# A change to a kernel

A Trainium2 kernel in raw Bass. Each change is traced through the code before it is run; then its result is given, and at the end why.

## The inputs

From the reference program:

~~~python
D_MODEL = 2048
BATCH = 1
SEQ = 512
DEPTH = 1
MIX_W = D_MODEL
ATT_W = MIX_W // 2
HEAD_DIM = 128
N_ATT_HEADS = ATT_W // HEAD_DIM
CONV_W = MIX_W // 4
CONV_TAPS = 3
POOL_W = MIX_W - ATT_W - CONV_W
POOL_WINDOWS = (2, 4, 8, 16)
POOL_GROUP = POOL_W // len(POOL_WINDOWS)
Q_BLOCK = 128
LN_EPS = 1e-5
DEEPNORM_ALPHA = (2 * DEPTH) ** 0.25
DEEPNORM_BETA = (8 * DEPTH) ** -0.25
IN_WIDTHS = (ATT_W, ATT_W, ATT_W, ATT_W, N_ATT_HEADS,
             CONV_W, CONV_W, CONV_W, CONV_W, POOL_W, POOL_W)
IN_W = sum(IN_WIDTHS)
IN_SPLITS = tuple(sum(IN_WIDTHS[:i + 1]) for i in range(len(IN_WIDTHS) - 1))
CHUNK = 64
D_MIX = D_MODEL
ATTN_WIDTH = D_MIX // 2
SSD_WIDTH = D_MIX - ATTN_WIDTH
ATTN_HEAD_DIM = 128
ATTN_Q_HEADS = ATTN_WIDTH // ATTN_HEAD_DIM
ATTN_KV_HEADS = 2
ROPE_THETA = 500000.0
ROPE_PARTIAL_DIV = 4
IDX_HEADS = 16
IDX_HEAD_DIM = 64
IDX_TOPK_MAX = 256
SSD_HEAD_DIM = 64
SSD_HEADS = SSD_WIDTH // SSD_HEAD_DIM
SSD_GROUPS = 4
SSD_STATE = 128
SSD_CONV = 4
def setup_inputs(seed=0):
    out = dict(first_inputs(seed))
    for name, value in second_inputs(seed + 1).items():
        if name != "x":
            out[name + "_2"] = value
    return out
def setup_inputs(seed=0):
    import zlib
    import numpy as np
    out = dict(_drawn_inputs(seed))
    spreads = {}
    factors = {'pool_scale': 4.027, 'conv_b_2': 8.0, 'd_skip_2': 2.692, 'ln_b_2': 5.569}
    for name, (base, spread) in spreads.items():
        noise = np.random.default_rng([zlib.crc32(name.encode()), seed]).standard_normal(out[name].shape)
        drawn = base * np.exp(spread * noise) if base else spread * noise
        out[name] = __import__('jax').numpy.asarray(drawn.astype(out[name].dtype))
    for name, factor in factors.items():
        out[name] = (out[name] * factor).astype(out[name].dtype)
    return out
~~~

## The kernel

This version passes the check below. Parts that the changes do not touch are left out, as marked.

~~~python
from contextlib import ExitStack, contextmanager
import concourse.bass as bass
from concourse import mybir
import numpy as np
P = 128
S = 512
D = 2048
QB = S // P
KT = D // P
UNIT = 1024
UK = UNIT // P
HEADS = 8
SSD_HEADS = 16
GROUPS = 4
# ... lines 15 to 28 left out
T_IDX = T_SSD + 6 * GROUPS
# ... lines 30 to 50 left out
        self.eng, self.sem, self.n, self.off = eng, sem, 0, 0
# ... lines 52 to 70 left out
def block_kernel(nc, x_t, x_rows, w_fg, stream, params, pool_w, ln1, ln2, rope_idx, rope_qk, out):
    fp32, fp32r = mybir.dt.float32, mybir.dt.float32r
    ACT, ALU, AX = mybir.ActivationFunctionType, mybir.AluOpType, mybir.AxisListType.X
    MULT, ADD, SUB, MIN, MAX = ALU.mult, ALU.add, ALU.subtract, ALU.min, ALU.max
    h_rows = nc.dram_tensor("h_rows", [S, D], fp32, kind="Internal").ap()
    decay_dram = nc.dram_tensor("decay_dram", [2 * SSD_HEADS, S], fp32, kind="Internal").ap()
    cum_dram = nc.dram_tensor("cum_dram", [HEADS, S], fp32, kind="Internal").ap()
    with ExitStack() as ctx:
        def sb(name, shape, dt=fp32):
            return ctx.enter_context(nc.sbuf_tensor(name, shape, dt))
        def sem(name):
            return ctx.enter_context(nc.semaphore(name))
        planes_hi = sb("planes_hi", [P, KT, S], fp32r)
        planes_lo = sb("planes_lo", [P, KT, S], fp32r)
        feats = sb("feats", [P, KT, S])
        raw_at = nc.sbuf_base
        raw = sb("raw", [P, 4, UNIT])
        w_hi = sb("w_hi", [P, 4, UNIT], fp32r)
        w_lo = sb("w_lo", [P, 4, UNIT], fp32r)
        kT_at = nc.sbuf_base
        kT = sb("kT", [P, 2, S])
        vN_at = nc.sbuf_base
        vN = sb("vN", [P, 2, QB, P])
        qT_at = nc.sbuf_base
        qT = sb("qT", [P, S])
# ... lines 96 to 105 stand in the diff
        ident = sb("ident", [P, P])
# ... lines 107 to 112 stand in the diff
        dtN = sb("dtN", [P, QB, 16])
        wN = sb("wN", [P, QB, 16])
        ecumN = sb("ecumN", [P, QB, 16])
        widxN = sb("widxN", [P, QB, 16])
        chunk_decay = sb("chunk_decay", [P, QB, 16])
        nmax = sb("nmax", [P, QB])
        rowsum = sb("rowsum", [P, QB])
        rinv = sb("rinv", [P, QB])
        stats = sb("stats", [P, QB, 4, 6])
        mv = sb("mv", [P, QB, 2])
        rstd = sb("rstd", [P, QB, 2])
        top8 = sb("top8", [P, QB, 8])
        ea = sb("ea", [SSD_HEADS, 1])
        table_of = sb("table_of", [P, 1])
        late_hi = [nc.alloc_sbuf_tensor_at("late_hi0", [P, UNIT], fp32r, offset=kT_at),
                   nc.alloc_sbuf_tensor_at("late_hi1", [P, UNIT], fp32r, offset=vN_at)]
        late_lo = [[nc.alloc_sbuf_tensor_at(f"late_lo{blk}{i}", [P, UNIT], fp32r, offset=a + i * 4 * UNIT)
                    for i in range(2)] for blk, a in ((0, qT_at), (1, raw_at + 2 * 4 * UNIT))]
        causal = rope_q[:, 1, :]
        cum_rows = rope_q[:, 0, :]
        poolw = probsT[:, 0, :].rearrange("p (g d) -> p g d", g=4)
        gamma = probsT[:, :, :].rearrange("p a b -> p (a b)")
# ... lines 135 to 147 left out
        def row(r):
            return feats[:, 4 * r:4 * r + 4, :].rearrange("p a b -> p (a b)")
        def half_row(r, i):
            return row(r)[:, HALF * i:HALF * i + HALF]
        def norm_part(r, i):
            return row(r)[:, NORM_CUTS[r][i]:NORM_CUTS[r][i + 1]]
# ... lines 154 to 158 left out
        LB = [rope_q[:, 0, :], rope_q[:, 1, :], vN[:, 0, :, :].rearrange("p j n -> p (j n)"), gate[:, :]]
        EB = [probsT[:, 3, :], qT[:, :], kT[:, 0, :], kT[:, 1, :]]
        SQ = [tmp[:, :], probsT[:, 2, :]]
# ... lines 162 to 164 left out
        banks = [ctx.enter_context(nc.psum_tensor(f"bank{i}", [P, S], fp32)) for i in range(8)]
        ACC, B, O, M = banks[0:2], banks[2:6], banks[6], banks[7]
        SETS = [B, [ACC[1], ACC[0], O, M]]
        BACK_SETS = [SETS, SETS[::-1]]
        TURNED = [B, [ACC[1], ACC[0], B[0], B[1]], [B[2], B[3], O, B[0]], [M, B[1], B[2], B[3]]]
        SCORES = [[B[1], B[2], B[3]], [B[0], O, M]]
# ... lines 171 to 179 left out
        fg_loaded, fg_zeroed = sem("fg_loaded"), sem("fg_zeroed")
        first_hi, first_ready = sem("first_hi"), sem("first_ready")
        half_loaded, warm_set = sem("half_loaded"), sem("warm_set")
        par_loaded, poolw_loaded = sem("par_loaded"), sem("poolw_loaded")
        rope_i_loaded, rope_q_loaded = sem("rope_i_loaded"), sem("rope_q_loaded")
        consts, waits_passed = sem("consts"), sem("waits_passed")
        plane_hi, planes_ready = sem("plane_hi"), sem("planes_ready")
        act_steps, dve_steps, pool_steps = sem("act_steps"), sem("dve_steps"), sem("pool_steps")
        fg_turn = sem("fg_turn")
        cum_ready, cum_turned = sem("cum_ready"), sem("cum_turned")
        cum_stored, cum_loaded = sem("cum_stored"), sem("cum_loaded")
        scores_done, logits_ready = sem("scores_done"), sem("logits_ready")
        probs_ready, probs_scaled = sem("probs_ready"), sem("probs_scaled")
        probs_turned, probsT_ready, pv_done = sem("probs_turned"), sem("probsT_ready"), sem("pv_done")
        feat_done = sem("feat_done")
        v_turned, v_ready = sem("v_turned"), sem("v_ready")
        pool_in, pool_done = sem("pool_in"), sem("pool_done")
        resid_loaded = [sem("resid_loaded0"), sem("resid_loaded1")]
        ln_loaded, rows_taken = sem("ln_loaded"), sem("rows_taken")
        var_ready, root_ready, rstd_ready = sem("var_ready"), sem("root_ready"), sem("rstd_ready")
        rows_scaled = sem("rows_scaled")
        rest_normed, rows_summed = sem("rest_normed"), sem("rows_summed")
# ... lines 202 to 208 stand in the diff
        relu_done = sem("relu_done")
        keys_found, keys_taken = sem("keys_found"), sem("keys_taken")
        k_shuffled, k_roped, q_roped = sem("k_shuffled"), sem("k_roped"), sem("q_roped")
# ... lines 212 to 217 stand in the diff
            return VEC_STEPS * g + r + (5 if g < GROUPS - 1 else 4)
        def carried(g):
            return VEC_STEPS * g + (4 if g < GROUPS - 1 else 8)
        def squared(g):
            return MM_STEPS * (g + 1) + (4 if g < GROUPS - 1 else 0)
        block = ctx.enter_context(nc.Block())
        @block.sync
        def _(sp):
            def load(m, s):
                sp.dma_start(raw[:, s, :], stream[at(4 * m + s - 2), :, :].rearrange("u p n -> p (u n)"))\
                    .then_inc(raw_loaded[s], 16)
            def load_x(c):
                k0, k1 = X_CUTS[c]
                sp.dma_start(feats[:, k0:k1, :], x_t[:, k0:k1, :]).then_inc(x_loaded[c], 16)
            sp.dma_start(raw[:, 2, 0:S], stream[0:1, :, 0:S].rearrange("u p n -> p (u n)")).then_inc(half_loaded, 16)
            load_x(1)
            load_x(2)
            sp.dma_start(raw[:, 2, S:UNIT], stream[0:1, :, S:UNIT].rearrange("u p n -> p (u n)")).then_inc(raw_loaded[2], 16)
            load_x(3)
            load_x(4)
            load(0, 3)
            for c in range(5, len(X_CUTS)):
                load_x(c)
            load(1, 0)
            load(1, 1)
            sp.wait_ge(first_ready, 3)
            load(1, 2)
            sp.wait_ge(first_ready, 4)
            load(1, 3)
            def load_next(m, s):
                sp.wait_ge(lo_ready, 4 * m + s - 7)
                load(m, s)
# ... lines 250 to 256 stand in the diff
                for s in range(4):
                    load_next(m, s)
            load_next(m_misc, 0)
            load_next(m_misc, 1)
            for s in (2, 3):
                sp.wait_ge(lo_ready, end_value(0, s + 2))
                load(m_misc, s)
            with sp.Fori(m_misc + 1, m0 + 2) as m:
                for s in range(4):
                    load_next(m, s)
            for g in range(GROUPS):
                for u in range(12):
                    if u == 2 * p0:
                        if g:
                            sp.wait_ge(ssd_mm, MM_STEPS * (g - 1) + 9)
                        else:
                            sp.wait_ge(decay_kept, 32)
                        load_decay(g, 0, LB)
                    load_next(m0 + 2 + 3 * g + u // 4, u % 4)
                    if u == 2 * p0:
                        load_decay(g, 1, EB)
            with sp.Fori(m0 + 2 + 3 * GROUPS, ROUNDS) as m:
                for s in range(4):
                    load_next(m, s)
            sp.wait_ge(rows_stored, STORED[1])
        @block.gpsimd
        def _(pool):
# ... lines 284 to 297 left out
            nc.gpsimd.memset(ones[:, :], 1.0).then_inc(consts, 1)
# ... lines 299 to 337 left out
        def _(pe):
            def mm(o, a, b, start=True, stop=True):
                return nc.tensor.matmul(o, a, b, start=start, stop=stop)
# ... lines 341 to 343 left out
            def project_first():
                pe.wait_ge(first_ready, 2)
                for e in range(KT):
# ... lines 347 to 351 left out
                    mm(M[:, :], fg_w[:, e, :], planes_hi[:, e, :], e == 0, False)
                    fg_last = mm(M[:, :], fg_w[:, e, :], planes_lo[:, e, :], False, e == KT - 1)
                    if k == UK - 1:
                        fg_last.then_inc(unit_used, 1)
                    mm(ACC[1][:, :], hi, planes_hi[:, e, :], e == 0, False)
                    mm(ACC[1][:, :], hi, planes_lo[:, e, :], False, False)
                    last = mm(ACC[1][:, :], lo, planes_hi[:, e, :], False, e == KT - 1)
                last.then_inc(unit_used, 2)
            def project(tile, acc_before, planes_cut=None, after={}):
# ... lines 361 to 363 left out
                for u in range(2):
                    s = 2 * p + u
                    pe.wait_ge(lo_ready, 4 * m + s - 3)
                    for k in range(UK):
# ... lines 368 to 371 left out
                        mm(ACC[p][:, :], hi, planes_hi[:, e, :], e == 0, False)
                        mm(ACC[p][:, :], hi, planes_lo[:, e, :], False, False)
                        last = mm(ACC[p][:, :], lo, planes_hi[:, e, :], False, e == KT - 1)
# ... lines 375 to 378 left out
            def project_half(tile, half, acc_before=None, after_unit={}):
# ... lines 380 to 383 left out
                for u in range(2):
# ... lines 385 to 387 left out
                    for k in range(UK):
# ... lines 389 to 392 left out
                        mm(ACC[p][:, tokens], hi, planes_hi[:, e, tokens], e == 0, False)
                        mm(ACC[p][:, tokens], hi, planes_lo[:, e, tokens], False, False)
                        last = mm(ACC[p][:, tokens], lo, planes_hi[:, e, tokens], False, e == KT - 1)
# ... lines 396 to 399 left out
            def head_scores(g):
                for i in range(QB):
                    n = P * (i + 1)
                    mm(B[i][:, 0:n], qT[:, P * i:n], kT[:, g, 0:n]).then_inc(scores_done, 1)
# ... lines 404 to 409 left out
            def head_pv(a, g, dst=O):
                pe.wait_ge(probsT_ready, a + 1)
                for j in range(QB):
                    last = mm(dst[:, P * j:S], vN[:, g, j, :], probsT[:, j, P * j:S], j == 0, j == QB - 1)
# ... lines 414 to 418 left out
            def turn_head_v(h):
                pe.wait_ge(acc_taken, T_HEAD1 + 4 * h + 3)
                turn_v(M, vT)
# ... lines 422 to 435 left out
            for _ in range(14):
                mm(O[:, 0:P], blank, blank)
# ... lines 438 to 464 left out
            def pool_window(g):
                pe.wait_ge(pool_in, 4 - g)
                mm(O[:, :], poolw[:, g, :], tmp[:, :]).then_inc(pool_done, 1)
# ... lines 468 to 472 left out
            def back_products(blk, db, n, s, k, r, end):
# ... lines 474 to 478 left out
                mm(o, planes_hi[:, e, rows], hi, n == 0, False)
                mm(o, planes_hi[:, e, rows], lo, False, False)
                return mm(o, planes_lo[:, e, rows], hi, False, end)
            def project_back(blk, first, after_unit, after_row_block):
# ... lines 483 to 499 left out
                for r in range(QB):
                    for v in ROW_UNITS[blk]:
# ... lines 502 to 509 left out
                        elif v == ROW_UNITS[blk][-1]:
# ... lines 511 to 540 left out
            def prepare():
                pe.wait_ge(prep_turn, 5)
                srcs = [cumT[:, :]] + [bias[0:SSD_HEADS, k, :] for k in range(4)]
                for k, src in enumerate(srcs):
                    for i in range(QB):
                        c = 64 * k + 16 * i
                        last = turn(M[:, c:c + 16], src[:, P * i:P * i + P])
                last.then_inc(prep_turned, 1)
            def spread_decay():
                pe.wait_ge(prep_ready, 1)
                mm(O[:, 0:64], last_row[:, :], ecumN[:, :, :].rearrange("p c h -> p (c h)")).then_inc(decay_spread, 1)
            def idx_scores(t, i):
                pe.wait_ge(idx_roped, t + 1)
                if t == 0 and i == 1:
                    pe.wait_ge(ssd_vec, carried(GROUPS - 1))
                elif t <= NARROW:
                    pe.wait_ge(relu_done, 6 * t + 2 * (i - 1))
                elif t == NARROW + 1:
                    pe.wait_ge(relu_done, 6 * t)
                else:
                    pe.wait_ge(relu_done, 6 * (t - 1) + 2 * i)
                n = P * (i + 1)
                for half in range(2):
# ... lines 564 to 570 stand in the diff
                for t, places in ((first, (1, 4, 7)), (second, (9, 12, 14))):
                    if t is not None:
                        for i, e in enumerate(places):
                            after[e] = lambda t=t, i=i + 1: idx_scores(t, i)
                return after
            def ssd_tile(n):
                after = {6 * GROUPS + 4: idx_between(0, 1), 6 * GROUPS + 5: idx_between(2, 3)}.get(n, {})
                project(tile_at(T_SSD, n), T_SSD + n - SK - 1, after=after)
            def ssd_turn(g):
                xbc = XBC[g % 2]
                pe.wait_ge(silu_done, 4 * g + 4)
                for c in range(QB):
                    chunk = slice(P * c, P * c + P)
                    last = mm(B[0][:, chunk], xbc[:, 0, chunk], xbc[:, 1, chunk])
# ... lines 585 to 591 stand in the diff
                    last.then_inc(ssd_mm, 1)
            def ssd_states(g):
                pe.wait_ge(ssd_vec, VEC_STEPS * g + 3)
                for c in range(QB - 1):
                    dst = (B[3] if c < 2 else O)[:, 256 * (c % 2):256 * (c % 2) + 256]
                    last = mm(dst, vT[:, P * c:P * c + P], states[:, c, :])
                last.then_inc(ssd_mm, 1)
            def ssd_heads(g, pair):
                pe.wait_ge(ssd_vec, VEC_STEPS * g + 10 + 2 * pair)
                dst = B[1 + pair]
                for c in range(QB):
                    chunk = slice(P * c, P * c + P)
                    for half in range(2):
                        r, lanes = 2 * pair + half, slice(64 * half, 64 * half + 64)
                        mm(dst[lanes, chunk], xdt[:, c, 64 * r:64 * r + 64], LB[r][:, chunk], True, c == 0)
                    for half in range(2 if c else 0):
                        r, lanes = 2 * pair + half, slice(64 * half, 64 * half + 64)
                        last = mm(dst[lanes, chunk], states[:, c, 64 * r:64 * r + 64], EB[r][:, chunk], False, True)
                        if c == QB - 1:
# ... lines 611 to 627 stand in the diff
                    spread_decay()
                ssd_tile(6 * it + 3)
                ssd_tile(6 * it + 4)
                if g >= 0:
                    ssd_heads(g, 0)
                ssd_tile(6 * it + 5)
                if g >= 0:
                    ssd_heads(g, 1)
                if it < GROUPS:
                    ssd_turn(it)
            project(tile_at(T_IDX, 6), T_IDX + 6 - SK - 1, after=idx_between(None, 4))
            ssd_squares(GROUPS - 1)
            project(tile_at(T_IDX, 7), T_IDX + 7 - SK - 1, after=idx_between(5, 6))
            project(tile_at(T_KV, 0), T_KV - SK - 1, after=idx_between(None, 7))
            for t in range(1, 4):
                project(tile_at(T_KV, t), T_KV + t - SK - 1)
            project(tile_at(T_HEAD2, 0), T_HEAD2 - SK - 1)
            pe.wait_ge(relu_done, 48)
            pe.wait_ge(acc_taken, T_KV + 4 - SK)
            turn_v(O, feats[:, 2, :])
            turn_v(M, feats[:, 3, :])
            project(tile_at(T_HEAD2, 1), T_HEAD2 - SK)
# ... lines 650 to 668 left out
        def _(act):
            step = Steps(act, act_steps)
            def signal(ins, s, value):
                ins.then_inc(s, 1)
                act.wait_ge(s, value)
# ... lines 674 to 701 left out
            def load_table(func):
                step(nc.scalar.activation(table_of[:, :], ones[:, 0:1], func))
            def head_exps(a):
                for i in range(QB):
                    n = P * (i + 1)
                    act.wait_ge(logits_ready, 4 * a + i + 1)
                    signal(nc.scalar.activation(probs[:, i, 0:n], probs[:, i, 0:n], ACT.Exp, bias=nmax[:, i:i + 1],
                                                scale=-1.0, accum_out=rowsum[:, i:i + 1]),
                           probs_ready, 4 * a + i + 1)
            def load_cum_row(a):
                act.dma_start(cum_rows, cum_dram[a:a + 1, :].to_broadcast([P, S])).then_inc(cum_loaded, 16)
# ... lines 713 to 741 left out
            signal(nc.scalar.activation(xs, M[0:HEADS, :], ACT.Identity,
                                        bias=par[0:HEADS, PC["b_f"]:PC["b_f"] + 1]), acc_taken, 1)
            act.wait_ge(fg_turn, 1)
            step(nc.scalar.activation(ls, ls, ACT.Exp))
# ... lines 746 to 762 left out
            load_table(ACT.Exp)
            for h in range(1, HEADS):
# ... lines 765 to 775 left out
                load_table(ACT.Exp)
# ... lines 777 to 806 left out
            def back_and_norm(blk, first, rows_in, after_cut):
# ... lines 808 to 825 left out
                if blk:
                    for db in range(4):
                        cols = slice(S * db, S * db + S)
                        act.dma_start(gamma1[db][:, :], ln1[0:1, cols].to_broadcast([P, S])).then_inc(ln1_loaded[db], 16)
                        act.dma_start(beta1[db][:, :], ln1[1:2, cols].to_broadcast([P, S])).then_inc(ln1_loaded[db], 16)
                    act.dma_start(gamma, ln2[0:1, :].to_broadcast([P, D])).then_inc(ln_loaded, 16)
                    act.dma_start(beta, ln2[1:2, :].to_broadcast([P, D])).then_inc(ln_loaded, 16)
# ... lines 833 to 872 left out
                def store_z(r):
                    act.wait_ge(rest_scaled, r + 1)
                    act.dma_start(h_rows[P * r:P * r + P, :], row(r)).then_inc(rows_stored, 16)
# ... lines 876 to 908 left out
            step(nc.scalar.activation(ea[:, :], par[0:SSD_HEADS, PC["a_log"]:PC["a_log"] + 1], ACT.Exp))
            act.wait_ge(prep_turn, 1)
            step(nc.scalar.activation(R[1], R[1], ACT.Exp))
            signal(nc.scalar.activation(R[1], R[1], ACT.Ln, bias=1.0), prep_turn, 2)
            turn_round(tile_at(T_SSD, 0))
            load_table(ACT.Exp)
            act.wait_ge(prep_turn, 3)
            step(nc.scalar.activation(R[1], R[1], ACT.Exp))
            signal(nc.scalar.activation(R[2], cumT[:, :], ACT.Exp), prep_turn, 4)
            act.dma_start(decay_dram[0:SSD_HEADS, :], cumT[:, :]).then_inc(decay_kept, 16)
            act.dma_start(decay_dram[SSD_HEADS:2 * SSD_HEADS, :], R[2]).then_inc(decay_kept, 16)
            def ssd_silu(it, k):
                act.wait_ge(acc_taken, T_SSD - SK + 6 * it + k + 1)
                xbc = XBC[it % 2][:, k, :]
                signal(nc.scalar.activation(xbc, xbc, ACT.Silu), silu_done, 4 * it + k + 1)
            def ssd_tile(it, k):
                n = 6 * it + k
                m, p = tile_at(T_SSD, n)
                if it == GROUPS and k >= 4:
                    idx_tile((m, p), 2 * k - 8, 2 * k - 7)
                elif n:
                    round_unit(m + 1, 2 * p)
# ... lines 931 to 936 stand in the diff
                    if k == 0:
                        act.wait_ge(feat_done, 16 + 2 * (it - 1))
                    take((m, p), QI[k], T_SSD - SK + n + 1)
                elif k >= 4:
                    if it >= 2:
                        act.wait_ge(feat_done, 16 + 2 * (it - 1))
                    if it == 1:
                        act.wait_ge(rows_stored, STORED[0])
                    act.wait_ge(acc_taken, T_SSD - SK + n)
# ... lines 946 to 955 stand in the diff
                for i in range(1, QB):
                    for half in range(2):
                        n = 6 * t + 2 * i - 1 + half
                        act.wait_ge(idx_scored, n)
                        if t == NARROW:
                            act.wait_ge(idx_summed, 6 * t)
                        elif n > 2:
                            act.wait_ge(idx_summed, n - 6 if t > NARROW else n - 2)
                        w = P * (i + 1)
                        signal(nc.scalar.activation(relu_of(t, i, half)[:, 0:w], scores_of(t, i, half)[:, 0:w], ACT.Relu),
                               relu_done, n)
            def idx_tile(tile, first=None, second=None):
                m, p = tile
                if first is not None:
                    relu_scores(first)
                round_unit(m + 1, 2 * p)
                if second is not None:
                    relu_scores(second)
                round_unit(m + 1, 2 * p + 1)
            for it in range(GROUPS + 1):
                for k in range(6):
                    ssd_tile(it, k)
# ... lines 978 to 984 stand in the diff
            idx_tile(t, None, 4)
            take(t, QI[6], T_IDX - SK + 7)
            ssd_root(GROUPS - 1)
            t = tile_at(T_IDX, 7)
            idx_tile(t, 5, 6)
            take(t, QI[7], T_IDX - SK + 8)
            act.dma_start(rope_q[:, :, :], rope_qk).then_inc(rope_q_loaded, 16)
            act.wait_ge(feat_done, 16 + 2 * GROUPS)
            for k, dst in enumerate((kT[:, 0, :], kT[:, 1, :], feats[:, 2, :], feats[:, 3, :])):
                t = tile_at(T_KV, k)
                if k == 0:
                    idx_tile(t, None, 7)
                else:
                    turn_round(t)
                take(t, dst, T_KV - SK + k + 1)
            t = tile_at(T_HEAD2, 0)
            turn_round(t)
            act.wait_ge(idx_summed, 48)
            take(t, tmp[:, :], T_HEAD2 - SK + 1)
            for g, src in ((0, O), (1, M)):
                act.wait_ge(v_turned, HEADS + 1 + g)
# ... lines 1006 to 1010 left out
            load_table(ACT.Exp)
            def head_tiles2(h):
# ... lines 1013 to 1025 left out
                act.wait_ge(feat_done, 16 + 2 * GROUPS + h)
                take_gate(t, T_HEAD2 - SK + 2 * h + 2)
                load_table(ACT.Exp)
# ... lines 1029 to 1033 left out
        def _(dve):
            V = nc.vector
            step = Steps(dve, dve_steps)
            def signal(ins, s, value):
                ins.then_inc(s, 1)
                dve.wait_ge(s, value)
# ... lines 1040 to 1083 left out
            def take_v(g, count):
                dve.wait_ge(v_turned, count)
                signal(V.tensor_copy(vN[:, g, :, :].rearrange("p j n -> p (j n)"), M[:, :]), v_ready, count)
# ... lines 1087 to 1106 left out
            step(V.tensor_copy(fg_low, M[32:32 + HEADS, :]))
# ... lines 1108 to 1144 left out
            bufs = [flat[:, 0:16 + S], flat[:, 16 + S:2 * (16 + S)]]
            for b in bufs:
                step(V.memset(b[:, 0:16], 0.0))
            for n, g in enumerate((3, 2, 1, 0)):
# ... lines 1149 to 1153 left out
                for lev in range(g + 1):
                    dst = bufs[lev % 2]
# ... lines 1156 to 1165 left out
            def back_and_norm(blk, first):
# ... lines 1167 to 1208 left out
                def finish_resid(db):
                    dve.wait_ge(resid_loaded[db % 2], 16 * (2 * blk + db // 2 + 1))
                    if blk:
                        x = resid[db % 2][:, :, :]
                        dve.wait_ge(ln1_loaded[db], 32)
                        step(V.tensor_mul(x, x, gamma1[db][:, :].unsqueeze(1).to_broadcast([P, QB, S])))
                        step(V.tensor_add(x, x, beta1[db][:, :].unsqueeze(1).to_broadcast([P, QB, S])))
# ... lines 1216 to 1226 left out
                    row_done(1)
                    scales(1)
                    scale_rest(1)
                    cut_turned(0)
                    scale_turned(1)
                    row_done(2)
                    scales(2)
                    scale_rest(2)
                    cut_turned(1)
                    row_done(3)
                    cut_turned(2, [0])
                    scales(3)
                    scale_rest(3)
                    scale_turned(2)
                    cut_turned(2, [1, 2, 3])
                    scale_turned(3)
                    cut_turned(3)
                else:
                    dve.wait_ge(ln_loaded, 32)
                    for r in range(QB):
                        row_done(r)
# ... lines 1248 to 1253 stand in the diff
                step(V.stream_shuffle(scratch[0:lanes, :], src[0:lanes, :], mask))
                step(V.tensor_mul(scratch[0:lanes, :], scratch[0:lanes, :], table[0:lanes, 1, :]))
                step(V.tensor_mul(dst[0:lanes, :], src[0:lanes, :], table[0:lanes, 0, :]))
                ins = V.tensor_add(dst[0:lanes, :], dst[0:lanes, :], scratch[0:lanes, :])
                if ins_signal is None:
                    step(ins)
                else:
                    signal(ins, ins_signal, value)
            swap8 = [i + 8 if i < 8 else i - 8 if i < 16 else i for i in range(32)]
            swap16 = [(i + 16) % 32 for i in range(32)]
            R = [bias[0:SSD_HEADS, k, :] for k in range(4)]
            misc, rates = ACC[T_MISC % 2], B[0][0:SSD_HEADS, :]
            dve.wait_ge(unit_used, 2 * T_MISC + 2)
            step(V.tensor_scalar(R[0], misc[64:80, :], par[0:SSD_HEADS, PC["dt_bias"]:PC["dt_bias"] + 1], None, ADD))
            signal(stt(R[1], R[0], -1.0, R[0], MULT, MIN), prep_turn, 1)
            step(V.tensor_scalar(R[3], misc[96:112, :], W_IDX_SCALE, None, MULT))
            signal(V.tensor_copy(k_idx[0:64, :], misc[0:64, :]), acc_taken, T_MISC - SK + 1)
            step(V.memset(R[2], 1.0))
            dve.wait_ge(prep_turn, 2)
            step(stt(R[0], R[0], 0.0, R[1], MAX, ADD))
            step(V.tensor_scalar(rates, R[0], ea[:, 0:1], -1.0, MULT, MULT))
# ... lines 1275 to 1286 left out
            def take_prepared():
                dve.wait_ge(prep_turned, 1)
                for k, dst in enumerate((cumN, dtN, wN, ecumN, widxN)):
                    ins = V.tensor_copy(dst[:, :, :], M[:, 64 * k:64 * k + 64].rearrange("p (c h) -> p c h", c=QB))
# ... lines 1291 to 1297 left out
            def conv_tile(n):
                it, k = divmod(n, 6)
                if it == GROUPS:
                    dve.wait_ge(acc_taken, T_SSD - SK + n + 1)
                    rope(QI[k], QI[k], P, rope_i, swap8, idx_roped, k + 1, padded[:, 16:16 + S])
                    return
                dve.wait_ge(unit_used, 2 * (T_SSD + n) + 2)
                dve.wait_ge(acc_taken, T_SSD - SK + n)
                src, dst, ch = ACC[(T_SSD + n) % 2], XBC[it % 2][:, k, :], 4 * it + k
                step(V.tensor_scalar(dst, src[:, :], col("conv_w2", 4 * ch + 3), col("conv_b2", ch), MULT, ADD))
                for back in (1, 2, 3):
                    ins = stt(dst[:, back:S], src[:, 0:S - back], col("conv_w2", 4 * ch + 3 - back), dst[:, back:S], MULT, ADD)
                    if back < 3:
                        step(ins)
                    else:
                        signal(ins, acc_taken, T_SSD - SK + n + 1)
            def ssd_rows(g):
                vv0 = VEC_STEPS * g
                dve.wait_ge(ssd_mm, turned(g, 2))
                signal(V.tensor_copy(vT[:, :], B[3][:, :]), ssd_vec, vv0 + 1)
                for t, src in ((0, O), (1, M)):
                    dve.wait_ge(ssd_mm, turned(g, 3 + t))
                    for col_of, dst in ((dtN, xdt), (wN, states)):
                        for h in range(2):
                            d = dst[:, :, P * t + 64 * h:P * t + 64 * h + 64]
                            x = src[:, :].rearrange("p (c f) -> p c f", c=QB)[:, :, 64 * h:64 * h + 64]
                            ins = V.tensor_mul(d, x, col_of[:, :, at(4 * g + 2 * t + h)].to_broadcast([P, QB, 64]))
                            if col_of is wN and h:
                                signal(ins, ssd_vec, vv0 + 2 + t)
# ... lines 1327 to 1333 stand in the diff
                    if c < QB - 1:
                        step(ins)
# ... lines 1336 to 1342 stand in the diff
            def ssd_carry(g):
                dve.wait_ge(ssd_mm, MM_STEPS * g + 5)
                step(V.tensor_copy(states[:, 1, :], B[3][:, 0:256]))
                for c in (1, 2):
                    new, old = states[:, c + 1, :], states[:, c, :]
                    dec = chunk_decay[:, c, at(4 * g, 4)].unsqueeze(2).to_broadcast([P, 4, 64])
                    step(V.tensor_mul(new.rearrange("p (h f) -> p h f", h=4), old.rearrange("p (h f) -> p h f", h=4), dec))
                    ins = V.tensor_add(new, new, (B[3][:, 256:512] if c == 1 else O[:, 0:256]))
                    if c == 1:
                        step(ins)
                    else:
                        signal(ins, ssd_vec, carried(g))
            def ssd_gated(g):
                dve.wait_ge(ssd_mm, MM_STEPS * g + 9)
                dve.wait_ge(acc_taken, T_SSD - SK + 6 * g + 6)
                for t in range(2):
                    sq, z = SQ[t], Z[g % 2][t]
# ... lines 1360 to 1368 stand in the diff
            def sum_scores(t):
                for i in range(1, QB):
                    for half in range(2):
                        n = 6 * t + 2 * i - 1 + half
                        w = P * (i + 1)
                        dve.wait_ge(relu_done, n)
                        relu, wi = relu_of(t, i, half)[:, 0:w], widxN[:, i, 2 * t + half:2 * t + half + 1]
                        if t == 0 and half == 0:
                            ins = V.tensor_scalar(bias[:, i, 0:w], relu, wi, None, MULT)
                        else:
                            ins = stt(bias[:, i, 0:w], relu, wi, bias[:, i, 0:w], MULT, ADD)
                        signal(ins, idx_summed, n)
            def rope_q_idx(t):
                dve.wait_ge(acc_taken, T_IDX - SK + t + 1)
                rope(QI[t], QI[t], P, rope_i, swap8, idx_roped, t + 1, padded[:, 16:16 + S])
            conv_tile(0)
            take_prepared()
            conv_tile(1)
            conv_tile(2)
            take_decay()
            conv_tile(3)
            for it in range(1, GROUPS + 1):
                g = it - 1
                if it >= 2:
                    ssd_gated(it - 2)
                ssd_rows(g)
                scores = B[0][:, :].rearrange("p (c n) -> p c n", c=QB)
                step(V.tensor_mul(scores, scores, upper[:, :].unsqueeze(1).to_broadcast([P, QB, P])))
                if it == 1:
                    dve.wait_ge(rows_stored, STORED[0])
                if it < GROUPS:
                    conv_tile(6 * it)
                else:
                    for r in range(4):
# ... lines 1403 to 1411 stand in the diff
                        segments(g, r)
                if it == 1:
                    dve.wait_ge(rope_i_loaded, 16)
                    rope(k_idx, k_idx, 64, rope_i, swap8, None, 0, bias[:, 0, :])
                    step(V.tensor_copy(k_idx[64:128, :], k_idx[0:64, :]))
                if it < GROUPS:
                    conv_tile(6 * it + 2)
                operands(g, 0, 9)
                operands(g, 1, 10)
                if it < GROUPS:
                    conv_tile(6 * it + 3)
# ... lines 1423 to 1430 stand in the diff
            sum_scores(2)
            sum_scores(3)
            ssd_gated(GROUPS - 1)
            rope_q_idx(5)
            sum_scores(4)
            rope_q_idx(6)
            sum_scores(5)
            ssd_normed(GROUPS - 1)
            sum_scores(6)
            rope_q_idx(7)
            sum_scores(7)
            for i in range(1, QB):
                step(V.memset(bias[0:64, i, P * i + 64:P * i + P], INADMISSIBLE))
            def shuffle_k(g):
                dve.wait_ge(acc_taken, T_KV - SK + 1 + g)
                signal(V.stream_shuffle((vT, gT)[g][:, :], kT[:, g, :], swap16), k_shuffled, g + 1)
            def rope_head(h):
                dve.wait_ge(acc_taken, T_HEAD2 - SK + 2 * h + 1)
                rope(qT, tmp, P, rope_q, swap16, q_roped, h + 1, padded[:, 16:16 + S])
            for r in range(TOPK // 8):
                if r in (2, 5):
                    waited()
# ... lines 1453 to 1517 left out
def kernel(**inputs):
# ... lines 1519 to 1535 left out
    for g in range(GROUPS):
# ... lines 1537 to 1579 left out
~~~

## The check

Each version is built for the chip and then run in the instruction-level simulator with its race detector on. The run must end, and the outputs must be finite and agree with the reference within bounds. A version can fail by a data race, a semaphore race, a deadlock, NaN or inf, wrong values, a read of memory that it has not written, or a refusal by the build. The simulator fills memory that was never written with NaN and refuses most reads of bytes that still belong to an earlier tile.

## Change 1, to the kernel above

~~~diff
--- before.py
+++ after.py
@@ -96,10 +96,12 @@
         vT = sb("vT", [P, S])
         gT = sb("gT", [P, S])
         gate = sb("gate", [P, S])
+        tmp_at = nc.sbuf_base
         tmp = sb("tmp", [P, S])
         padded = sb("padded", [P, 16 + S])
         bias = sb("bias", [P, QB, S])
         probs = sb("probs", [P, QB, S])
+        probsT_at = nc.sbuf_base
         probsT = sb("probsT", [P, QB, S])
         wide = sb("wide", [P, D])
         rope_q = sb("rope_q", [P, 2, S])
@@ -107,6 +109,9 @@
         upper = sb("upper", [P, P])
         last_row = sb("last_row", [P, P])
         ones = sb("ones", [P, P])
+        ones_r = sb("ones_r", [P, P], fp32r)
+        sq_hi = nc.alloc_sbuf_tensor_at("sq_hi", [P, S], fp32r, offset=probsT_at + 2 * 4 * S)
+        sq_lo = nc.alloc_sbuf_tensor_at("sq_lo", [P, S], fp32r, offset=tmp_at)
         par = sb("par", [P, NPAR])
         cumT = sb("cumT", [SSD_HEADS, S])
         cumN = sb("cumN", [P, QB, 16])
@@ -202,7 +207,7 @@
         rows_turned, rows_stored = sem("rows_turned"), sem("rows_stored")
         rest_scaled, act_scaled, bank_scaled = sem("rest_scaled"), sem("act_scaled"), sem("bank_scaled")
         ln1_loaded = [sem(f"ln1_loaded{db}") for db in range(4)]
-        decay_kept, decay_loaded = sem("decay_kept"), [sem(f"decay_loaded{r}") for r in range(4)]
+        decay_kept, decay_loaded = sem("decay_kept"), [[sem(f"decay_loaded{of}{r}") for r in range(4)] for of in range(2)]
         prep_turn, prep_turned = sem("prep_turn"), sem("prep_turned")
         prep_ready, decay_spread = sem("prep_ready"), sem("decay_spread")
         idx_roped, idx_scored, idx_summed = sem("idx_roped"), sem("idx_scored"), sem("idx_summed")
@@ -212,6 +217,10 @@
         silu_done = sem("silu_done")
         ssd_mm, ssd_vec, ssd_exp = sem("ssd_mm"), sem("ssd_vec"), sem("ssd_exp")
         MM_STEPS, VEC_STEPS, EXP_STEPS = 10, 13, 6
+        def exp_value(g, r):
+            return EXP_STEPS * g + r + 1 - (2 if g == GROUPS - 1 else 0)
+        def root_value(g):
+            return EXP_STEPS * g + 5 + (4 if g == GROUPS - 2 else 0)
         def turned(g, t):
             return MM_STEPS * g + t - (1 if g else 0)
         def segmented(g, r):
@@ -250,7 +259,7 @@
             def load_decay(g, of, bufs):
                 for r in range(4):
                     row = SSD_HEADS * of + 4 * g + r
-                    sp.dma_start(bufs[r], decay_dram[row:row + 1, :].to_broadcast([P, S])).then_inc(decay_loaded[r], 16)
+                    sp.dma_start(bufs[r], decay_dram[row:row + 1, :].to_broadcast([P, S])).then_inc(decay_loaded[of][r], 16)
             m0, p0 = tile_at(T_SSD, 6)
             m_misc = tile_at(T_MISC, 0)[0]
             with sp.Fori(2, m_misc) as m:
@@ -564,7 +573,7 @@
                     lanes = slice(64 * half, 64 * half + 64)
                     bank = scores_of(t, i, half)
                     if t == NARROW + 1 and bank is M:
-                        pe.wait_ge(ssd_exp, EXP_STEPS * (GROUPS - 1) + 5)
+                        pe.wait_ge(ssd_exp, root_value(GROUPS - 1))
                     mm(bank[:, 0:n], QI[t][lanes, P * i:n], k_idx[lanes, 0:n]).then_inc(idx_scored, 1)
             def idx_between(first=None, second=None):
                 after = {}
@@ -585,7 +594,7 @@
                 last.then_inc(ssd_mm, 1)
                 for src, dst in ((0, B[3]), (2, O), (3, M)):
                     if src == 3 and g >= 2:
-                        pe.wait_ge(ssd_exp, EXP_STEPS * (g - 2) + 5)
+                        pe.wait_ge(ssd_exp, root_value(g - 2))
                     for c in range(QB):
                         chunk = slice(P * c, P * c + P)
                         last = turn(dst[:, chunk], xbc[:, src, chunk])
@@ -611,17 +620,20 @@
                             last.then_inc(ssd_mm, 1)
             def ssd_squares(g):
                 pe.wait_ge(ssd_vec, VEC_STEPS * g + 13 + (3 if g < GROUPS - 1 else 0))
-                mm(M[:, :], ones[:, :], SQ[0]).then_inc(ssd_mm, 1)
+                mm(M[:, :], ones_r[:, :], sq_hi[:, :], True, False)
+                mm(M[:, :], ones_r[:, :], sq_lo[:, :], False, True).then_inc(ssd_mm, 1)
             for it in range(GROUPS + 1):
                 g = it - 1
                 if it:
                     ssd_tile(6 * it)
                 if g >= 1:
                     ssd_squares(g - 1)
+                if it == GROUPS:
+                    ssd_states(g)
                 ssd_tile(6 * it + 1)
                 if g < 0:
                     prepare()
-                else:
+                elif it < GROUPS:
                     ssd_states(g)
                 ssd_tile(6 * it + 2)
                 if g < 0:
@@ -931,6 +943,9 @@
                     if it < GROUPS and 1 <= k <= 4:
                         ssd_silu(it, k - 1)
                     round_unit(m + 1, 2 * p + 1)
+                if k == 0 and it == GROUPS:
+                    for r in range(4):
+                        ssd_exps(it - 1, r)
                 if k == 0 and it >= 2:
                     ssd_root(it - 2)
                 if it == GROUPS:
@@ -946,10 +961,10 @@
                     take((m, p), Z[it % 2][k - 4], T_SSD - SK + n + 1, ACT.Silu)
             def ssd_exps(g, r):
                 act.wait_ge(ssd_vec, segmented(g, r))
-                signal(nc.scalar.activation(LB[r], LB[r], ACT.Exp), ssd_exp, EXP_STEPS * g + r + 1)
+                signal(nc.scalar.activation(LB[r], LB[r], ACT.Exp), ssd_exp, exp_value(g, r))
             def ssd_root(g):
                 act.wait_ge(ssd_mm, squared(g))
-                n = EXP_STEPS * g + 5
+                n = root_value(g)
                 signal(nc.scalar.activation(gT[:, :], M[:, :], ACT.Ln, bias=EPS, scale=1.0 / 256), ssd_exp, n)
                 signal(nc.scalar.activation(gT[:, :], gT[:, :], ACT.Exp, scale=-0.5), ssd_exp, n + 1)
             def relu_scores(t):
@@ -978,7 +993,7 @@
                     if it == 1 and k == 0:
                         act.wait_ge(rows_stored, STORED[0])
                         act.dma_start(rope_i, rope_idx).then_inc(rope_i_loaded, 16)
-                    if it and k == (2 if it < GROUPS else 1):
+                    if 0 < it < GROUPS and k == 2:
                         for r in range(4):
                             ssd_exps(it - 1, r)
             t = tile_at(T_IDX, 6)
@@ -1248,6 +1263,7 @@
                         scales(r)
                         norm_rows(r)
             back_and_norm(0, T_BACK1)
+            step(V.tensor_copy(ones_r[:, :], ones[:, :]))
             SK = BACK_TILES
             def rope(dst, src, lanes, table, mask, ins_signal, value, scratch):
                 waited()
@@ -1327,7 +1343,7 @@
                             else:
                                 step(ins)
             def segments(g, r):
-                dve.wait_ge(decay_loaded[r], 32 * (g + 1))
+                dve.wait_ge(decay_loaded[0][r], 16 * (g + 1))
                 for c in range(QB):
                     cols = LB[r][:, P * c:P * c + P]
                     ins = V.tensor_scalar(cols, cols, cumN[:, c, at(4 * g + r)], 0.0, SUB, MIN)
@@ -1336,7 +1352,8 @@
                     else:
                         signal(ins, ssd_vec, segmented(g, r))
             def operands(g, r, value):
-                dve.wait_ge(ssd_exp, EXP_STEPS * g + r + 1)
+                dve.wait_ge(ssd_exp, exp_value(g, r))
+                dve.wait_ge(decay_loaded[1][r], 16 * (g + 1))
                 L, E = LB[r], EB[r]
                 step(V.tensor_mul(L, L, B[0][:, :]))
                 signal(V.tensor_mul(E, E, XBC[g % 2][:, 1, :]), ssd_vec, VEC_STEPS * g + value)
@@ -1360,9 +1377,11 @@
                     step(stt(sq, XBC[g % 2][:, 2 + t, :], col("d_skip", 2 * g + t), B[1 + t][:, :], MULT, ADD))
                     step(V.tensor_mul(z, z, sq))
                     step(V.tensor_mul(sq, z, z))
-                signal(V.tensor_add(SQ[0], SQ[0], SQ[1]), ssd_vec, VEC_STEPS * g + 13)
+                step(V.tensor_add(SQ[0], SQ[0], SQ[1]))
+                step(V.tensor_copy(sq_hi[:, :], SQ[0]))
+                signal(V.tensor_sub(sq_lo[:, :], SQ[0], sq_hi[:, :].bitcast(fp32)), ssd_vec, VEC_STEPS * g + 13)
             def ssd_normed(g):
-                dve.wait_ge(ssd_exp, EXP_STEPS * g + 6)
+                dve.wait_ge(ssd_exp, root_value(g) + 1)
                 for t in range(2):
                     signal(stt(feats[:, HEADS + 2 * g + t, :], Z[g % 2][t], col("norm_w", 2 * g + t), gT[:, :],
                                MULT, MULT), feat_done, 17 + 2 * g + t)
@@ -1403,9 +1422,8 @@
                         segments(g, r)
                 if it >= 2:
                     ssd_normed(it - 2)
-                if it == GROUPS:
-                    conv_tile(6 * it)
-                conv_tile(6 * it + 1)
+                if it < GROUPS:
+                    conv_tile(6 * it + 1)
                 ssd_carry(g)
                 if it < GROUPS:
                     for r in range(4):
@@ -1423,8 +1441,8 @@
                 operands(g, 2, 11)
                 operands(g, 3, 12)
                 if it == GROUPS:
-                    conv_tile(6 * it + 2)
-                    conv_tile(6 * it + 3)
+                    for k in range(4):
+                        conv_tile(6 * it + k)
             sum_scores(0)
             sum_scores(1)
             rope_q_idx(4)
~~~

### Trace

1. The diff, hunk by hunk:
 - `tmp_at`, `probsT_at` record addresses.
 - `ones_r` is a new fp32r [128,128]. `sq_hi` is laid over `probsT[:, 2, :]`, `sq_lo` over `tmp`.
 - `decay_loaded` becomes 2 x 4 semaphores.
 - `exp_value`, `root_value` renumber `ssd_exp`.
 - `load_decay` increments `decay_loaded[of][r]`.
 - PE `idx_scores` and `ssd_turn` wait on `root_value`.
 - `ssd_squares` is two fp32r matmuls into M. `ssd_states(3)` moves ahead of tile 25.
 - ACT `ssd_exps(3)` moves to k = 0 of it = 4, ahead of `ssd_root(2)`.
 - DVE writes `ones_r`; `segments` and `operands` wait on separate loads; `ssd_gated` makes the hi and lo parts; the four rope tiles 24..27 move behind `operands(3, .)`.

2. Space. In bytes per partition: planes and feats 98304; raw, w_hi, w_lo 49152; kT, vN 8192; qT, vT, gT, gate, tmp 10240; padded 2112; bias, probs, probsT, wide 32768; rope_q 4096; ident, upper, last_row, ones 2048; cumT 2048; the six [P,4,16] tensors 1536; small ones about 736 with padding. That is 211232. `ones_r` adds 512, giving 211744, against about 212992 usable by the Trainium skill's page SBUF. `par` must then stay under about 1,200 bytes, about 300 columns. NPAR is left out; the columns named in the printed code (64 for `conv_w2`, 16 for `conv_b2`, 8 each for `d_skip` and `norm_w`, a few more) are well below that. No overflow is shown.

3. Do the aliases land right? `probsT` rows are 4*S = 2048 bytes, so `probsT_at + 2*4*S` is row 2, which is `SQ[1]`; `tmp_at` is `SQ[0]`. `late_hi` is placed by the same call. Whether that call moves the allocation base is not printed; the name takes an explicit offset, and no fault is shown.

4. Does the split destroy its own data? DVE order: `SQ[0] = SQ[0] + SQ[1]` (row 2 now dead), `sq_hi = copy(SQ[0])` into row 2, then `sq_lo = SQ[0] - sq_hi` in place over tmp. Input and output have equal addresses element by element, and each earlier write closes with `step`. `tensor_sub` has two SBUF inputs both starting at partition 0, so there is no quadrant difference. A `tensor_tensor` has no 2-port mode, so the in-place form is in order. Closed.

5. Is the matmul legal and accurate? Both operands are fp32r and the result is fp32 in one bank. The first has start, the second does not, so hi and lo add in M. `ones_r` holds 1.0, and lo keeps the remainder of the rounding. M is 512 fp32 columns, one bank. Closed.

6. Who writes `ones_r`? `step(V.tensor_copy(ones_r[:, :], ones[:, :]))` after `back_and_norm(0, T_BACK1)`. PE reads it after `ssd_vec` 16, later on the same DVE stream. `ones` comes from the pool memset with `consts`; DVE's own wait is left out, but it has by then consumed a whole block of ACT and PE work. No failure follows.

7. Can PE still be reading the parts when they are rewritten? `ssd_squares(g-1)` precedes `ssd_heads(g, .)` on PE, and matmuls complete in program order. `ssd_gated(g)` waits `ssd_mm` 10g+9: for g = 1, 19, after squares(0) at 14; for g = 3, 39, after squares(2) at 34. After squares(3), ACT's `take(t, tmp...)` lies behind `ssd_root(3)`, which waits 40. Row 2 might be a relu target, since `relu_of` is left out. The relus of t = 4 are the only ones alongside squares(3), and the same code ran them unordered with the `SQ[1]` writes of `ssd_gated(3)`. Relus of t = 5 on follow `ssd_root(3)` on ACT. So no write meets the longer read on this count.

8. `ssd_exp` numbers on ACT: exps(0) 1..4; root(0) 5,6; exps(1) 7..10; root(1) 11,12; exps(2) 13..16; then at it = 4, k = 0 exps(3) and root(2); root(3) last. `exp_value(3, r)` = 18+r+1-2 = 17..20. `root_value(2)` = 12+5+4 = 21, with 22 its second. `root_value(3)` = 23, then 24. Every signal matches. Waits: `ssd_turn(2)` 5, `ssd_turn(3)` 11, `idx_scores` 23, `ssd_normed(2)` 22, all the intended events.

9. `ssd_mm` numbers. turn(3) gives 30..33; at it = 4 squares(2) is 34, states(3) 35, heads 36..39, squares(3) 40. The relative order of squares and states is unchanged, so `squared(2)` = 34 and `ssd_carry(3)`'s 35 hold. Moving states(3) earlier keeps its wait for `ssd_vec` 42; rows(3) has by then read B[3] and O, so there is no PSUM conflict.

10. `ssd_vec` numbers at g = 3: rows 40..42, segments 43..46 (`segmented` = 39+r+4), carry 47, operands 48..51, gated 52. The new DVE order is still rows, segments, normed(2), carry, operands. Match.

11. Does it = 4 deadlock? ACT k = 0 rounds its two units (PE tile 24 precedes squares), then waits for segments(3), which need rows(3) and the LB load. For LB(3), SP waits `ssd_mm` 29, and the loads before it need only units rounded during tile 23 or earlier. So LB arrives. root(2) needs squares(2), which needs 42. normed(2) on DVE needs 22; then feat_done 22 frees ACT's `take` of QI[0]. PE meanwhile passes tile 24, squares(2), states(3), tile 25, and tile 26 waits for that take. No cycle.

12. EB(3) is issued after `load_next(m0 + 11, 2*p0)`, which needs a unit rounded in tile 24. That `round_unit` stands before `ssd_exps` on ACT. `operands` then get `decay_loaded[1][r]` = 64. Closed.

13. Are the split counts races? One 16 per g and r on each. The next LB and EB loads follow `ssd_mm` 10(g-1)+9, after heads, which followed operands and both waits. One DMA is in flight per semaphore, so 16(g+1) means all landed.

14. The moved ropes. Tiles 24..27 for it = 4 only wait `acc_taken` (ACT's `take` signals it) and raise `idx_roped` 1..4. PE first needs `idx_roped` in tile 28. DVE reaches rope 24 after operands(3, 3), which need `ssd_exp` 20 and EB but nothing of tile 28. Rope 27 needs tile 27 taken at ACT k = 3. ACT's relus at k = 4 need `idx_summed` from `sum_scores(0)`, next on DVE. heads(3) need 49 and 51, already given. No cycle, and each index is roped once.

15. gT: root(3) writes it after 40, which follows normed(2) through gated(3). M: squares(3) follows root(2) by the same chain. Both close.

16. No fault is found. The riskiest new access is PE's later read of `probsT[:, 2, :]` through `sq_hi`; `dve.wait_ge(ssd_mm, MM_STEPS * g + 9)` and the wait in `ssd_root(3)` close it. What remains are unseen lines (NPAR, `relu_of`, the allocation call). The forecast is a pass.

Verdict before the run: it passes the check (chance of passing: 84 in 100).

### Result

The version passed the check. It also gave the right result on a Trainium2 chip.

## Why change 1 passed

A near version deadlocked:

~~~text
DeadlockException: Deadlock detected!
simulate(): machine quiescent with 8 timeline(s) still parked — deadlock:
  Core 0: ACT waits for an instruction of its own.
  The program has branches, so an instruction said to be still to come may never run.
  Core 0: ACT is stuck at I-9322 (EventSemaphore, just before kernel.py:957): ssd_exp (Sem195) is 17 and must be >= 19. ACT I-9323 (Activation, kernel.py:957) would add 1, but comes 1 instruction after this wait, on the same engine; 6 more instructions would add to it.
[cut]
~~~

From that version to this one (the hunks that bear on the fault; 2 others are left out):

~~~diff
--- before.py
+++ after.py
@@ -218,4 +218,8 @@
         ssd_mm, ssd_vec, ssd_exp = sem("ssd_mm"), sem("ssd_vec"), sem("ssd_exp")
         MM_STEPS, VEC_STEPS, EXP_STEPS = 10, 13, 6
+        def exp_value(g, r):
+            return EXP_STEPS * g + r + 1 - (2 if g == GROUPS - 1 else 0)
+        def root_value(g):
+            return EXP_STEPS * g + 5 + (4 if g == GROUPS - 2 else 0)
         def turned(g, t):
             return MM_STEPS * g + t - (1 if g else 0)
@@ -940,4 +944,7 @@
                         ssd_silu(it, k - 1)
                     round_unit(m + 1, 2 * p + 1)
+                if k == 0 and it == GROUPS:
+                    for r in range(4):
+                        ssd_exps(it - 1, r)
                 if k == 0 and it >= 2:
                     ssd_root(it - 2)
@@ -955,8 +962,8 @@
             def ssd_exps(g, r):
                 act.wait_ge(ssd_vec, segmented(g, r))
-                signal(nc.scalar.activation(LB[r], LB[r], ACT.Exp), ssd_exp, EXP_STEPS * g + r + 1)
+                signal(nc.scalar.activation(LB[r], LB[r], ACT.Exp), ssd_exp, exp_value(g, r))
             def ssd_root(g):
                 act.wait_ge(ssd_mm, squared(g))
-                n = EXP_STEPS * g + 5
+                n = root_value(g)
                 signal(nc.scalar.activation(gT[:, :], M[:, :], ACT.Ln, bias=EPS, scale=1.0 / 256), ssd_exp, n)
                 signal(nc.scalar.activation(gT[:, :], gT[:, :], ACT.Exp, scale=-0.5), ssd_exp, n + 1)
@@ -983,7 +990,4 @@
             for it in range(GROUPS + 1):
                 for k in range(6):
-                    if it == GROUPS and k == 0:
-                        for r in range(4):
-                            ssd_exps(it - 1, r)
                     ssd_tile(it, k)
                     if it == 1 and k == 0:
@@ -1349,5 +1353,5 @@
                         signal(ins, ssd_vec, segmented(g, r))
             def operands(g, r, value):
-                dve.wait_ge(ssd_exp, EXP_STEPS * g + r + 1)
+                dve.wait_ge(ssd_exp, exp_value(g, r))
                 dve.wait_ge(decay_loaded[1][r], 16 * (g + 1))
                 L, E = LB[r], EB[r]
@@ -1378,5 +1382,5 @@
                 signal(V.tensor_sub(sq_lo[:, :], SQ[0], sq_hi[:, :].bitcast(fp32)), ssd_vec, VEC_STEPS * g + 13)
             def ssd_normed(g):
-                dve.wait_ge(ssd_exp, EXP_STEPS * g + 6)
+                dve.wait_ge(ssd_exp, root_value(g) + 1)
                 for t in range(2):
                     signal(stt(feats[:, HEADS + 2 * g + t, :], Z[g % 2][t], col("norm_w", 2 * g + t), gT[:, :],
~~~

The easiest place to break was the count in `ssd_exp`. `ssd_exps(3)` now runs on ACT before `ssd_root(2)`, while the old numbers assumed the reverse order.

In the near version the loop called `ssd_exps(it - 1, r)` before `ssd_tile(it, k)` and still waited for `EXP_STEPS * g + r + 1`, which is 19 for g = 3, r = 0. The increments before it were exps and roots of groups 0 and 1 (12) and exps(2) (4), so 16. The activation made 17, the value in the message. The missing increments were all later on ACT: exps(3) r = 1..3, root(2) and root(3), that is 3 + 2 + 2 = 7, the message's one plus six. ACT waited for itself.

Here `exp_value` takes 2 off for the last group, giving 17..20, and `root_value(2)` adds 4, giving 21 and then 22. `root_value(3)` stays 23, then 24. The consumers use the same functions: `operands` waits for 17..20 and `ssd_normed(2)` for 22. The rule comes from the code: `signal` increments by one and then waits on its own engine, so each value must equal the count in issue order.

The `exp_value` and `root_value` lines prevent the near version's hang. What the move into `ssd_tile` alone contributes was not run.

The trace in hindsight. The forecast was right. Step 8 decided it: 17..20, 21 and 22, 23 and 24, recounted, match the issue order.

Step 1 is false where it says "the four rope tiles 24..27 move behind `operands(3, .)`": only 24 and 25 move, since `conv_tile(6*it + 2)` and `conv_tile(6*it + 3)` already stood there. Step 14 repeats it as "The moved ropes. Tiles 24..27". Its wait counts hold.

Steps 2, 3, 6 and 7 rested partly on left-out lines: NPAR, the allocation call, DVE's wait for `ones`, and `relu_of`. The pass settles the space and shows no race or unwritten read in the simulator; the chip run gave the right result.

To carry over. When steps on one engine that signal one semaphore and then wait on it swap order, recount every signalled value and every consumer's wait in the new issue order, including the last-group exceptions.
